# A change to a kernel

A Trainium2 kernel in Tile. Each change is traced through the code before it is run; then its result is given, and at the end why.

## The inputs

From the reference program:

~~~python
D_MODEL = 1024
BATCH = 1
SEQ = 256
DEPTH = 2
GRID_W = 64
CTX_LEN = 256
N_EVEN = (DEPTH + 1) // 2
N_ODD = DEPTH // 2
MOD_CHUNKS = 6
DN_HEADS = 4
DN_DK = 128
DN_DV = 128
DN_SHORT_CONV = 5
DN_CHUNK = 64
QK_W = DN_HEADS * DN_DK
V_W = DN_HEADS * DN_DV
QKV_W = 2 * QK_W + V_W
AB_W = 2 * 2 * DN_HEADS
Z_W = V_W
DN_W = V_W
FN_GROUPS = 4
FN_GROUP_W = 128
FN_W = FN_GROUPS * FN_GROUP_W
HYB_IN_W = QKV_W + AB_W + Z_W + FN_W
MIX_W = DN_W + FN_W
CONF_D = D_MODEL
CONF_K = 31
MOE_EXPERTS = 32
MOE_GROUPS = 8
EXPERTS_PER_GROUP = MOE_EXPERTS // MOE_GROUPS
MOE_GROUP_SCORE_K = 2
MOE_TOP_K = 2
MOE_FF = 512
NORM_EPS = 1e-6
POS_BASE = 10000.0
kernel_name = 'hybrid_deltanet_fnet_conformer_moe_dit'
_drawn_inputs = setup_inputs
def setup_inputs(seed: int = 0) -> dict:
    key = jax.random.key(seed)
    ks = jax.random.split(key, 28)
    f32 = jnp.float32
    d = D_MODEL
    def nrm(k, shape, scale):
        return jax.random.normal(k, shape, f32) * scale
    dt = jnp.exp(jax.random.uniform(ks[11], (N_EVEN, 2, DN_HEADS), f32, math.log(1e-3), math.log(1e-1)))
    return {
        'x': nrm(ks[0], (BATCH, SEQ, d), 1.0),
        'c': nrm(ks[1], (BATCH, d), 1.0),
        'ctx': nrm(ks[2], (BATCH, CTX_LEN, d), 1.0),
        'c_ctx': nrm(ks[3], (d,), 1.0),
        'ada_w': nrm(ks[4], (DEPTH, d, MOD_CHUNKS * d), 0.5 * d ** -0.5),
        'ada_b': nrm(ks[5], (DEPTH, MOD_CHUNKS * d), 0.02),
        'norm1_g': 1.0 + nrm(ks[6], (DEPTH, d), 0.05),
        'norm2_g': 1.0 + nrm(ks[7], (DEPTH, d), 0.05),
        'hyb_w_in': nrm(ks[8], (N_EVEN, d, HYB_IN_W), d ** -0.5),
        'dn_conv_w': nrm(ks[9], (N_EVEN, DN_SHORT_CONV, QKV_W), DN_SHORT_CONV ** -0.5),
        'dn_a_log': jnp.log(jax.random.uniform(ks[10], (N_EVEN, 2, DN_HEADS), f32, 1.0, 16.0)),
        'dn_dt_bias': dt + jnp.log(-jnp.expm1(-dt)),
        'dn_onorm_g': 1.0 + nrm(ks[12], (N_EVEN, DN_DV), 0.05),
        'hyb_w_out': nrm(ks[13], (N_EVEN, MIX_W, d), MIX_W ** -0.5),
        'conf_w1': nrm(ks[14], (N_ODD, d, 2 * CONF_D), d ** -0.5),
        'conf_b1': nrm(ks[15], (N_ODD, 2 * CONF_D), 0.02),
        'conf_dw_w': nrm(ks[16], (N_ODD, CONF_K, CONF_D), CONF_K ** -0.5),
        'conf_dw_b': nrm(ks[17], (N_ODD, CONF_D), 0.02),
        'conf_ln_g': 1.0 + nrm(ks[18], (N_ODD, CONF_D), 0.05),
        'conf_ln_b': nrm(ks[19], (N_ODD, CONF_D), 0.02),
        'conf_w2': nrm(ks[20], (N_ODD, CONF_D, d), CONF_D ** -0.5),
        'conf_b2': nrm(ks[21], (N_ODD, d), 0.02),
        'router_w': nrm(ks[22], (d, MOE_EXPERTS), d ** -0.5),
        'router_bias': nrm(ks[23], (MOE_EXPERTS,), 0.01),
        'moe_w_gate': nrm(ks[24], (DEPTH, MOE_EXPERTS, d, MOE_FF), d ** -0.5),
        'moe_w_up': nrm(ks[25], (DEPTH, MOE_EXPERTS, d, MOE_FF), d ** -0.5),
        'moe_w_down': nrm(ks[26], (DEPTH, MOE_EXPERTS, MOE_FF, d), MOE_FF ** -0.5),
        'final_g': 1.0 + nrm(ks[27], (d,), 0.05),
    }
def setup_inputs(seed=0):
    import zlib
    import numpy as np
    out = dict(_drawn_inputs(seed))
    spreads = {}
    factors = {'ctx': 2.998,
     'c_ctx': 4.466,
     'dn_onorm_g': 4.13,
     'conf_b1': 8.0,
     'conf_dw_b': 8.0,
     'conf_ln_g': 6.789,
     'conf_ln_b': 8.0,
     'conf_b2': 8.0}
    for name, (base, spread) in spreads.items():
        noise = np.random.default_rng([zlib.crc32(name.encode()), seed]).standard_normal(out[name].shape)
        drawn = base * np.exp(spread * noise) if base else spread * noise
        out[name] = jnp.asarray(drawn.astype(out[name].dtype))
    for name, factor in factors.items():
        out[name] = (out[name] * factor).astype(out[name].dtype)
    return out
~~~

## The kernel

This version passes the check below. Parts that the changes do not touch are left out, as marked.

~~~python
import math
from contextlib import ExitStack
import numpy as np
import concourse.bass as bass
import concourse.tile as tile
from concourse import mybir
F32 = mybir.dt.float32
I32 = mybir.dt.int32
AF = mybir.ActivationFunctionType
# ... lines 10 to 16 stand in the diff
T = 256
NH = 4
EPS = 1e-6
QSCALE = 128.0 ** -0.5
# ... lines 21 to 24 left out
def _layout(table, items):
    off = 0
    for name, n in items:
        table[name] = (off, off + n)
        off += n
    return off
LEVELS = (8, 16)
N_CM = _layout(CONST_COLS, [
    ("ident", 128), ("ones", 128), ("tlt", 128), ("slot", 128), ("fold", 128), ("sel2", 8), ("selab", 32),
    ("rank_l", 16), ("iota8", 8), ("pr", 16), ("pc", 256),
# ... lines 35 to 41 stand in the diff
    ("ada_b", 96), ("n1", 16), ("n2", 16), ("cw", 60), ("b1", 16), ("dww", 248), ("dwb", 8),
    ("lng", 8), ("lnb", 8), ("b2", 8), ("fin", 8),
])
N_ROW = _layout(ROW_COLS, [("rb", 32), ("alog", 8), ("dtb", 8), ("on", 128)])
def _consts():
    cm = np.zeros((P, N_CM), np.float32)
    cx = np.zeros((P, N_CX), np.float32)
    def put(name, a):
        c, tab = (cm, CONST_COLS) if name in CONST_COLS else (cx, MIX_COLS)
        lo, hi = tab[name]
        c[:, lo:hi] = np.asarray(a, np.float32).reshape(P, hi - lo)
    i = np.arange(P)
    r, q = i[:, None], i[None, :]
    same = (r // 64) == (q // 64)
    lt, gt, le, ge = (same & (r < q)), (same & (r > q)), (same & (r <= q)), (same & (r >= q))
    def two(f, b):
        return np.stack([f, b], 1)
# ... lines 59 to 63 left out
    put("ident", np.eye(P))
    put("lhs_d", two(gt, lt))
    put("rg_m", two(chunk(le), chunk(ge)))
    put("cum", two(le, ge))
    put("half", two(np.broadcast_to(r < 64, (P, P)), np.broadcast_to(r >= 64, (P, P))))
    put("strict", two(chunk(lt), chunk(gt)))
    put("incl", two(chunk(le), chunk(ge)) * QSCALE)
    a, b = (i % 32)[:, None], np.arange(32)[None, :]
    lev = []
    for s in LEVELS:
# ... lines 74 to 80 stand in the diff
    put("bd4", ((i % 32)[:, None] // 8) == np.arange(4)[None])
    put("tlt", r < q)
    put("ones", np.ones((P, P)))
    s2 = np.zeros((P, 8))
# ... lines 85 to 90 left out
    put("sel2", s2)
    put("selab", sab)
    t = np.arange(T)
    ang = 2 * np.pi * ((t[:, None] * t[None, :]) % T) / T
    put("cs", (np.cos(ang) / 16.0).reshape(2, P, T).transpose(1, 0, 2))
    put("ss", (np.sin(ang) / 16.0).reshape(2, P, T).transpose(1, 0, 2))
    angw = 2 * np.pi * ((i[:, None] * i[None, :]) % P) / P
    put("cw", np.cos(angw) / math.sqrt(128.0))
    put("sw", -np.sin(angw) / math.sqrt(128.0))
    put("slot", np.broadcast_to(i[None], (P, 128)))
    put("fold", (r == q % 64))
    ii, jj = np.arange(4)[:, None], np.arange(4)[None, :]
    put("rank_l", np.broadcast_to((jj < ii).reshape(1, 16), (P, 16)))
    put("iota8", np.broadcast_to(np.arange(8)[None] + 100.0, (P, 8)))
    quarter = D // 4
    omega = (1.0 / np.power(np.float32(10000.0), np.arange(quarter, dtype=np.float32) / np.float32(quarter))).astype(np.float32)
    def axis(n):
        an = np.arange(n, dtype=np.float32)[:, None] * omega[None, :]
        return np.concatenate([np.sin(an), np.cos(an)], -1)
    put("pr", axis(T // 64).T.reshape(4, P, 4).transpose(1, 0, 2))
    put("pc", axis(64).T.reshape(4, P, 64).transpose(1, 0, 2))
    return cm, cx
class Ring:
    def __init__(self, nc, plan):
        self.nc = nc
        self.plan = plan
        self.at = {}
        self.issued = 0
        self.queue = {}
        self.free = []
    def add(self, tiles):
        self.free = list(tiles) + self.free
        self.pump()
    def pump(self):
        while self.issued < len(self.plan):
            kind, src = self.plan[self.issued]
            if kind is None:
                self.nc.sync.dma_start(*src)
                self.issued += 1
                continue
            if not self.free:
                return
            t = self.free.pop(0)
            shp = list(src.shape)
            v = t if len(shp) == 2 else t.rearrange("p (a b) -> p a b", a=shp[1])
            self.nc.sync.dma_start(v, src)
            self.at[self.issued] = t
            self.queue.setdefault(kind, []).append(self.issued)
            self.issued += 1
    def can(self, kind, n):
        return len(self.queue.get(kind, ())) >= n
    def take(self, n, kind="w"):
        q = self.queue[kind]
        ids, self.queue[kind] = q[:n], q[n:]
        assert len(ids) == n
        return ids, [self.at[j] for j in ids]
    def done(self, ids):
        for i in ids:
            self.free.append(self.at.pop(i))
        self.pump()
    def state(self):
        return dict(self.at), self.issued, {k: list(v) for k, v in self.queue.items()}, list(self.free)
    def restore(self, st):
        self.at, self.issued, self.queue, self.free = dict(st[0]), st[1], {k: list(v) for k, v in st[2].items()}, list(st[3])
class Streams:
# ... lines 156 to 158 left out
    def add(self, gen, prio, ready=None):
        self.s.append([self.t if ready is None else ready, prio, len(self.s), gen])
    def run(self):
        while self.s:
            can = [x for x in self.s if x[0] <= self.t]
# ... lines 164 to 174 left out
def build(nc, tc, A, ctx, dbg=None):
    dbg = dbg or {}
    ve, se, ge, te = nc.vector, nc.scalar, nc.gpsimd, nc.tensor
    cst = ctx.enter_context(tc.tile_pool(name="cst", bufs=1))
    cm = cst.tile([P, N_CM], F32, name="cm")
    col = cst.tile([P, N_COL], F32, name="col")
    row = cst.tile([P, N_ROW], F32, name="row")
    xT = cst.tile([P, KT, T], F32, name="xT")
    cv = cst.tile([P, KT, 2], F32, name="cv")
    rw = cst.tile([P, KT, 32], F32, name="rw")
    mods = cst.tile([P, 2, 48], F32, name="mods")
    modc = cst.tile([P, 16], F32, name="modc")
    eps = cst.tile([P, 1], F32, name="eps")
    sil = cst.tile([P, KT, 62], F32, name="sil")
    cx = None
    def C(name, r=None, **kw):
        if name in CONST_COLS:
            lo, hi = CONST_COLS[name]
            v = cm[:, lo:hi]
        else:
            lo, hi = MIX_COLS[name]
            v = cx[:, lo:hi]
        return v.rearrange(r, **kw) if r else v
    def CC(name):
        lo, hi = COL_COLS[name]
        return col[:, lo:hi]
    def RR(name):
        lo, hi = ROW_COLS[name]
        return row[:, lo:hi]
    ident = C("ident")
    ones = C("ones")
    q = nc.sync
    q.dma_start(cv, A["cv"])
    q.dma_start(cm, A["cm"])
    q.dma_start(xT, A["xin"])
    q.dma_start(col, A["col"])
    ve.memset(eps, EPS)
    ge.memset(sil, 0.0)
    se.activation(sil[:, :, 30:32], cv, AF.Silu)
    def blk(ap, j):
        b = ap[:, 512 * j:512 * (j + 1)].rearrange("(k p) f -> p k f", p=P)
        return [b[:, 0:4], b[:, 4:8]]
    def rsqrt_bc(out, ps, scale):
        se.activation(out, ps, AF.Ln, bias=eps, scale=scale)
        se.activation(out, out, AF.Exp, scale=-0.5)
    def MOD(l, i):
        return mods[:, l, 8 * i:8 * i + 8]
    def wblk():
        ids, (a, b) = ring.take(2)
        va = a.rearrange("p (k f) -> p k f", k=4)
        vb = b.rearrange("p (k f) -> p k f", k=4)
        return ids, lambda k, lo, hi: (va if k < 4 else vb)[:, k % 4, lo:hi]
    def slots(name, n):
        pool = ctx.enter_context(tc.tile_pool(name=name, bufs=1, side=RIGHT, reuse_waits="tile"))
        return [pool.tile([P, 2048], F32, name=f"{name}_{i}") for i in range(n)]
    def expert_plan(l, e):
        out = []
        for w in (A["gate"], A["up"]):
            v = w[l, e].rearrange("(p k) f -> p (k f)", p=P)
            out += [v[:, 0:2048], v[:, 2048:4096]]
        for h in range(2):
            out.append(A["down"][l, e, 256 * h:256 * h + 256].rearrange("(k p) d -> p k d", p=P))
        return out
    with ExitStack() as c0:
        ma = c0.enter_context(tc.tile_pool(name="ma", bufs=1))
        h2 = c0.enter_context(tc.tile_pool(name="h2", bufs=2))
        pps = c0.enter_context(tc.tile_pool(name="pps", bufs=1, space=PSUM))
        cx = ma.tile([P, N_CX], F32, name="cx")
        wab = ma.tile([P, KT, 32], F32, name="wab")
# ... lines 244 to 266 stand in the diff
            add("w", expert_plan(0, e))
        for j in range(2):
            add("w", blk(A["conf_w1"], j) + blk(A["conf_w1"], j + 2))
        for j in range(2):
            add("w", blk(A["conf_w2"], j))
        for e in range(32):
# ... lines 273 to 278 stand in the diff
        vtm = ma.tile([P, NH, 4, 128], F32, name="vtm")
        ftm = ma.tile([P, 2, 512], F32, name="ftm")
# ... lines 281 to 293 stand in the diff
        cds = ma.tile([P, 2, 4, 8], F32, name="cds")
        sc4 = ma.tile([P, 4, NH, 8], F32, name="sc4")
        bp, necg, btl, qecg = (sc4[:, i] for i in range(4))
        ready = set()
# ... lines 298 to 311 stand in the diff
            for i in range(4):
                te.matmul(pm[:, 8 * i:8 * i + 8], sb[:, 128 * i:128 * i + 128], C("sel2"), start=True, stop=True)
            bias = CC("ada_b")[:, 0:16].rearrange("p (b i) -> p b i", i=4)
            src = pm[:, 0:32].rearrange("p (i b m) -> p b i m", i=4, m=2)
            ve.tensor_tensor(mods[:, 0, 0:16].rearrange("p (b i) -> p b i", i=4), src[:, :, :, 0], bias, op=ALU.add)
            ve.tensor_tensor(modc[:, 0:16].rearrange("p (b i) -> p b i", i=4), src[:, :, :, 1], bias, op=ALU.add)
# ... lines 318 to 343 stand in the diff
        def bt4(m, n=4):
            return m.unsqueeze(2).to_broadcast([m.shape[0], 2, n, m.shape[-1]])
        def hps(name):
            return pps.tile([P, 512], F32, name=name, tag="hd", bufs=4)
        def head(hd):
            dh = [slice(4 * d + hd, 4 * d + hd + 1) for d in range(2)]
            gv = gt_.rearrange("p t (d h) -> p d t h", d=2)[:, :, :, hd]
            bv = bt_.rearrange("p t (d h) -> p d t h", d=2)[:, :, :, hd]
            rg = h2.tile([P, 2, 4, 64], F32, name="rg", tag="A")
# ... lines 353 to 365 stand in the diff
                te.matmul(pkv[:, tt], kT[:, hd, 128 * tt:128 * tt + 128], kT[:, hd, 128 * tt:128 * tt + 128], start=True, stop=True)
            yield 1.4, 0.2
            pd = hps("pd")
            pdv = pd.rearrange("p (d t c) -> p d t c", d=2, t=4)
            for d in range(2):
                te.matmul(pd[:, 256 * d:256 * d + 256], C("lhs_d")[:, 128 * d:128 * d + 128], rg[:, d], start=True, stop=True)
# ... lines 372 to 386 stand in the diff
            ve.tensor_tensor(cmp_, C("d8").unsqueeze(1).to_broadcast([P, 8, 8]), cmp_, op=ALU.subtract)
            R = h2.tile([P, 8, 8, 8], F32, name="R", tag="A")
            ge.tensor_tensor(R, cmp_.unsqueeze(2).to_broadcast([P, 8, 8, 8]),
                             C("d8").unsqueeze(1).unsqueeze(3).to_broadcast([P, 8, 8, 8]), op=ALU.mult)
            yield 0.9, 7.0
            pA = hps("pA")
            te.matmul(pA, C("blk8"), R.rearrange("p s j c -> p (s j c)"), start=True, stop=True)
            pAv = pA.rearrange("p (d t j c) -> p d t j c", d=2, t=4, j=8)
            U8 = h2.tile([P, 2, 4, 8], F32, name="U8", tag="H")
            ve.tensor_copy(U8.rearrange("p d t c -> p (d t) c"), C("d8").unsqueeze(1).to_broadcast([P, 8, 8]))
            sub = h2.tile([P, 2, 4, 8], F32, name="sub", tag="I")
            for i in range(1, 8):
                for d in range(2):
                    c = i if d == 0 else 7 - i
                    js = slice(0, c + 1) if d == 0 else slice(c, 8)
                    ve.tensor_tensor(sub[:, d, :, js], pAv[:, d, :, js, c], U8[:, d, :, js], op=ALU.mult)
# ... lines 403 to 466 stand in the diff
                yield 0.0, 0.5
            pq = hps("pq")
            pqv = pq[:, 0:256].rearrange("p (t c) -> p t c", t=2)
            for tt in range(2):
                te.matmul(pqv[:, tt], kT[:, hd, 256 + 128 * tt:384 + 128 * tt], qT[:, hd, 128 * tt:128 * tt + 128], start=True, stop=True)
            Pm = h2.tile([P, 2, 2, 64], F32, name="Pm", tag=f"N{hd}", bufs=1)
            for hf in range(2):
                rs = slice(64 * hf, 64 * hf + 64)
                ve.tensor_tensor(Pm[rs], pqv[rs, :, rs].unsqueeze(1).to_broadcast([64, 2, 2, 64]), dI[rs], op=ALU.mult)
            yield 0.5, 0.1
            St = None
            for st in range(8):
                info = []
                for d in range(2):
                    g = st if d == 0 else ((3 - st) if st < 4 else (11 - st))
                    info.append((d, g, g // 2, slice(64 * (g % 2), 64 * (g % 2) + 64)))
                isx = st >= 4
                r_ = h2.tile([P, 128], F32, name="r_", tag=f"r{hd}", bufs=1)
                if st == 0:
                    for d, g, tt, rs in info:
                        ge.tensor_copy(r_[rs], vtm[rs, hd, tt])
                else:
                    px = hps("px")
                    for d, g, tt, rs in info:
                        te.matmul(px[rs, 0:128], kT[:, hd, 64 * g:64 * g + 64], St[:, d], start=True, stop=True)
                    for d, g, tt, rs in info:
                        ve.scalar_tensor_tensor(r_[rs], px[rs, 0:128], necg[rs, hd, st:st + 1], vtm[rs, hd, tt], op0=ALU.mult, op1=ALU.add)
                yield 0.35, 0.75
                pw = hps("pw")
                for d, g, tt, rs in info:
                    te.matmul(pw[rs, 0:128], U[rs, 4 * d + tt, :], r_[rs], start=True, stop=True)
                vn = h2.tile([P, 128], F32, name="vn", tag=f"vn{hd}", bufs=1)
                vt2 = h2.tile([P, 128], F32, name="vt2", tag=f"vt{hd}", bufs=1)
                if st < 7:
                    ve.tensor_scalar(vt2, pw[:, 0:128], btl[:, hd, st:st + 1], None, op0=ALU.mult)
                if isx:
                    se.activation(vn, pw[:, 0:128], AF.Copy, scale=bp[:, hd, st:st + 1])
                yield 0.35, 0.5
                So = St
                if st < 7:
# ... lines 507 to 513 stand in the diff
                        for d, g, tt, rs in info:
                            ve.scalar_tensor_tensor(Sn[:, d], St[:, d], cds[:, g % 2, tt, dh[d]], pS[:, 128 * d:128 * d + 128], op0=ALU.mult, op1=ALU.add)
                    St = Sn
                if isx:
                    po = hps("po")
                    for d, g, tt, rs in info:
                        te.matmul(po[rs, 0:128], Pm[rs, d, tt - 2, :], vn[rs], start=True, stop=True)
                    for d, g, tt, rs in info:
                        te.matmul(po[rs, 128:256], qT[:, hd, 64 * g - 256:64 * g - 192], So[:, d], start=True, stop=True)
                    o2 = h2.tile([P, 128], F32, name="o2", tag=f"o{hd}", bufs=1)
                    se.copy(o2, po[:, 0:128])
                    for d, g, tt, rs in info:
                        dst = onum[rs, tt - 2, 128 * hd:128 * hd + 128]
                        if st >= 6:
                            ge.tensor_tensor(o2[rs], o2[rs], dst, op=ALU.add)
                        ve.scalar_tensor_tensor(dst, po[rs, 128:256], qecg[rs, hd, st:st + 1], o2[rs], op0=ALU.mult, op1=ALU.add)
                yield (1.2 if isx else 0.6), 0.75
            ready.add(("o", hd))
        def bulk():
            c9 = ExitStack()
            pj = c9.enter_context(tc.tile_pool(name="pj", bufs=2))
            cid, (xc,) = ring.take(1)
            xc = xc.rearrange("p (k t) -> p k t", k=KT)
            for k in range(KT):
                xk = xT[:, k, :].rearrange("p (r c) -> p r c", c=64)
                if k < 4:
                    pos = C("pr")[:, 4 * k:4 * k + 4].unsqueeze(2).to_broadcast([P, 4, 64])
                else:
                    pos = C("pc")[:, 64 * (k - 4):64 * (k - 3)].unsqueeze(1).to_broadcast([P, 4, 64])
# ... lines 543 to 551 left out
            rsqrt_bc(rstd, ps, 1.0 / D)
            h = pj.tile([P, KT, 512], F32, name="h", bufs=1)
            for k in range(KT):
                for s in range(2):
                    sl = slice(256 * s, 256 * s + 256)
# ... lines 557 to 579 left out
            def gates_a():
                pab2 = pps.tile([P, 512], F32, name="pab2", tag="ada")
                for tt in range(4):
                    te.matmul(pab2[:, 16 * tt:16 * tt + 16], abs_[:, 128 * tt:128 * tt + 128], C("selab")[:, 0:16], start=True, stop=True)
                ab = ma.tile([P, 4, 16], F32, name="ab")
                ve.tensor_copy(ab, pab2[:, 0:64].rearrange("p (a b) -> p a b", a=4))
                ea = ma.tile([P, 8], F32, name="ea")
                sp = ma.tile([P, 4, 8], F32, name="sp")
                sp2 = ma.tile([P, 4, 8], F32, name="sp2")
                se.activation(bt_, ab[:, :, 8:16], AF.Sigmoid)
                se.activation(ea, RR("alog"), AF.Exp)
                ve.tensor_tensor(sp, ab[:, :, 0:8], RR("dtb").unsqueeze(1).to_broadcast([P, 4, 8]), op=ALU.add)
# ... lines 592 to 597 left out
                ve.scalar_tensor_tensor(gt_, sp, -1.0, ea.unsqueeze(1).to_broadcast([P, 4, 8]), op0=ALU.mult, op1=ALU.mult)
            def gates_b():
                gps = pps.tile([P, 512], F32, name="gps", tag="ada")
                cum = C("cum", "p (d c) -> p d c", d=2)
                tail = C("lhs_d", "p (d c) -> p d c", d=2)
                half = C("half", "p (d c) -> p d c", d=2)
# ... lines 604 to 606 left out
                for hf in range(2):
                    te.matmul(gps[:, 64 + 32 * hf:96 + 32 * hf], half[:, hf], gt_, start=True, stop=True)
                ecum = ma.tile([P, 2, 4, 8], F32, name="ecum")
# ... lines 610 to 617 left out
                for hf in range(2):
                    rs = slice(64 * hf, 64 * hf + 64)
                    for i in range(4):
                        ve.tensor_copy(sc4[rs, i, :, hf::2].rearrange("p h s -> p s h"), quad[rs, i, :, 0:4])
                        for tp in range(2):
                            s0_ = 2 * (1 - tp) + (1 - hf)
                            ve.tensor_copy(sc4[rs, i, :, s0_:s0_ + 5:4].rearrange("p h s -> p s h"), quad[rs, i, tp::2, 4:8])
            def conv(dst, ps_, tile_i, nseg):
                w5 = CC("cw").rearrange("p (j m) -> p j m", j=5)[:, :, tile_i]
                d3 = dst.rearrange("p (s t) -> p s t", s=nseg)
                p3 = ps_.rearrange("p (s t) -> p s t", s=nseg)
                se.activation(d3, p3, AF.Copy, scale=w5[:, 2:3])
                for j in (0, 1, 3, 4):
                    o = j - 2
                    a, b = max(0, -o), 256 - max(0, o)
                    ve.scalar_tensor_tensor(d3[:, :, a:b], p3[:, :, a + o:b + o], w5[:, j:j + 1], d3[:, :, a:b], op0=ALU.mult, op1=ALU.add)
            def l2(dst, n):
                sq = pj.tile([P, 512], F32, name="sql", tag="sq")
                se.activation(sq[:, 0:n], dst, AF.Square)
                ps_ = pps.tile([P, 512], F32, name="l2ps", tag="ada")
                te.matmul(ps_[:, 0:n], ones, sq[:, 0:n], start=True, stop=True)
                rs_ = pj.tile([P, 512], F32, name="l2r", tag="rstd", bufs=1)
# ... lines 640 to 656 stand in the diff
                    gates_a()
# ... lines 658 to 667 stand in the diff
                    S.add(head(1), 1)
                vT = pj.tile([P, 512], F32, name="vT", tag="vT", bufs=1)
                conv(vT, pp, 8 + hd, 2)
                se.activation(vT, vT, AF.Silu)
                yield 8.0, 4.0
                pt = pps.tile([P, 512], F32, name="ptv", tag="bulk", bufs=3)
                for tt in range(4):
# ... lines 675 to 701 stand in the diff
            cs2, ss2 = C("cs", "p (t c) -> p t c", t=2), C("ss", "p (t c) -> p t c", t=2)
            for g in range(4):
                pf = pps.tile([P, 512], F32, name="pf", tag="bulk", bufs=3)
                for i, m in enumerate((cs2, ss2)):
# ... lines 706 to 708 left out
                se.copy(gf, pf)
                yield 1.8, 0.6
                pf2 = pps.tile([P, 512], F32, name="pf2", tag="bulk", bufs=3)
                te.matmul(pf2[:, 0:256], C("cw"), gf[:, 0:256], start=True, stop=False)
                te.matmul(pf2[:, 0:256], C("sw"), gf[:, 256:512], start=False, stop=True)
                se.copy(mix[:, 4 + g, :], pf2[:, 0:256])
# ... lines 715 to 722 stand in the diff
                first, last = kt == 4, kt == NH - 1
                for kk in range(KT):
                    w = ws[kk // 4].rearrange("p (k f) -> p k f", k=4)[:, kt % 4, 128 * (kk % 4):128 * (kk % 4) + 128]
                    te.matmul(po[kk // 2][:, 256 * (kk % 2):256 * (kk % 2) + 256], w, mix[:, kt, :],
                              start=first and kk % 2 == 0, stop=last, skip_group_check=True)
            while not ring.can("w", 2):
                yield 0.0, 1.0
            ids, ws = ring.take(2)
            for kt in range(4, 8):
                out_k(kt, ws)
                yield 3.5, 0.0
            ring.done(ids)
            while not ring.can("w", 2):
                yield 0.0, 1.0
            ids, ws = ring.take(2)
            ssq = ma.tile([P, NH, 2], F32, name="ssq_o")
            for hd in range(NH):
                while ("o", hd) not in ready:
                    yield 0.0, 0.5
                for tt in range(2):
                    osq = h2.tile([P, 128], F32, name="osq", tag=f"r{hd}", bufs=1)
                    se.activation(osq, onum[:, tt, 128 * hd:128 * hd + 128], AF.Square, accum_out=ssq[:, hd, tt:tt + 1])
# ... lines 745 to 748 left out
                yield 0.0, 2.5
                pt = hps("pto")
                for tt in range(2):
                    te.transpose(pt[:, 128 * tt:128 * tt + 128], onum[:, tt, 128 * hd:128 * hd + 128], ident)
                se.copy(mix[:, hd, :], pt[:, 0:256])
                yield 0.1, 0.5
                out_k(hd, ws)
                yield 3.5, 0.0
            ring.done(ids)
            for kk in range(KT):
                ve.scalar_tensor_tensor(xT[:, kk, :], po[kk // 2][:, 256 * (kk % 2):256 * (kk % 2) + 256], MOD(0, 2)[:, kk:kk + 1], xT[:, kk, :], op0=ALU.mult, op1=ALU.add)
            yield 0.0, 0.0
        S.add(bulk(), 9)
        S.run()
    if "x1" in dbg:
        q.dma_start(A["x1"], xT)
        return
    ring.add(slots("rb", NR2))
    def moe(l):
        with ExitStack() as c1:
            mp = c1.enter_context(tc.tile_pool(name=f"mp{l}", bufs=1))
            pg = c1.enter_context(tc.tile_pool(name=f"pg{l}", bufs=2, space=PSUM))
# ... lines 771 to 774 left out
            with ExitStack() as c2:
# ... lines 776 to 800 left out
                for tt in range(2):
                    for hk in range(2):
                        pt = pg.tile([P, 512], F32, name="ptt", tag="gu", bufs=4)
                        for k in range(4):
                            te.transpose(pt[:, 128 * k:128 * k + 128], tT[:, 4 * hk + k, 128 * tt:128 * tt + 128], ident)
                        dst = ttok[:, tt].rearrange("t (k p) -> t p k", k=8)[:, 64 * hk:64 * hk + 64, :]
# ... lines 807 to 912 left out
            def down(us, hid, y, n, first, last):
                pt = pg.tile([P, 512], F32, name="pth", tag="tr")
# ... lines 915 to 935 left out
            def group(g, n, more):
# ... lines 937 to 962 left out
                for j in range(4):
                    ids, us = ring.take(6)
# ... lines 965 to 983 left out
            for g in range(8):
                rv = nc.values_load(cnt[0:1, g:g + 1], min_val=0, max_val=256)
                st = ring.state()
# ... lines 987 to 999 left out
    with ExitStack() as c3:
        wk1 = c3.enter_context(tc.tile_pool(name="wk1", bufs=1))
        s1 = c3.enter_context(tc.tile_pool(name="s1", bufs=2))
        pc = c3.enter_context(tc.tile_pool(name="pc", bufs=4, space=PSUM))
# ... lines 1004 to 1019 left out
        b1 = CC("b1")
        for jb in range(2):
            vid, wv = wblk()
            gid, wg = wblk()
            for i in range(4):
                kt = 4 * jb + i
                pu = pc.tile([P, 512], F32, name="pu1", tag="pu")
# ... lines 1027 to 1055 left out
        for jb in range(2):
            ids, w = wblk()
            for i in range(4):
                kk = 4 * jb + i
                pu = pc.tile([P, 512], F32, name="pu1", tag="pu")
# ... lines 1061 to 1085 left out
def host_arrays(i):
# ... lines 1087 to 1104 left out
    row = np.zeros((P, N_ROW), f)
# ... lines 1106 to 1119 left out
def kernel(**inputs):
# ... lines 1121 to 1124 left out
    A = {n: nc.dram_tensor(n, a.shape, mybir.dt.from_np(a.dtype), kind="ExternalInput").ap() for n, a in arrays.items()}
    A["y"] = nc.dram_tensor("y", (P, KT, T), F32, kind="ExternalOutput").ap()
# ... lines 1127 to 1132 left out
~~~

## The check

Each version is built for the chip and then run in the instruction-level simulator with its race detector on. The run must end, and the outputs must be finite and agree with the reference within bounds. A version can fail by a data race, a semaphore race, a deadlock, NaN or inf, wrong values, a read of memory that it has not written, or a refusal by the build. The simulator fills memory that was never written with NaN and refuses most reads of bytes that still belong to an earlier tile. Tile gives a tile its slot at its first write; tiles of one tag take their slots in the order in which the code first writes them, while other ready work may be reordered; a deadlock over slots is found when the kernel is built.

## Change 1, to the kernel above

~~~diff
--- before.py
+++ after.py
@@ -10,7 +10,8 @@
 ALU = mybir.AluOpType
 PSUM = bass.MemoryType.PSUM
 RIGHT = "right"
-NR1, NRX, NR2 = 4, 3, 10
+ADA_LAT = 2.6
+NR1, NRX, NR2 = 3, 3, 10
 P = 128
 D = 1024
 KT = 8
@@ -35,7 +36,7 @@
 ])
 N_CX = _layout(MIX_COLS, [
     ("lhs_d", 256), ("rg_m", 128), ("cum", 256), ("half", 256), ("strict", 128), ("incl", 128),
-    ("lev", 64 * len(LEVELS)), ("bd8", 64), ("blk8", 128), ("d8", 8), ("bd4", 4),
+    ("lev", 256 * len(LEVELS)), ("diag", 128), ("off", 128), ("bd8", 64), ("blk8", 128), ("d8", 8), ("bd4", 4),
     ("cs", 512), ("ss", 512), ("cw", 128), ("sw", 128),
 ])
 N_COL = _layout(COL_COLS, [
@@ -74,7 +75,11 @@
         low = ((a // (2 * s)) == (b // (2 * s))) & ((a // s) % 2 == 1) & ((b // s) % 2 == 0)
         up = ((a // (2 * s)) == (b // (2 * s))) & ((a // s) % 2 == 0) & ((b // s) % 2 == 1)
         lev.append(two(low, up))
-    put("lev", np.stack(lev, 1))
+    blk = i // 32
+    own = (blk[:, None, None] == np.arange(4)[None, :, None])
+    put("lev", np.stack([np.stack([(m[:, d][:, None, :] & own).reshape(P, P) for d in range(2)], 1) for m in lev], 1))
+    put("diag", blk[:, None] == blk[None, :])
+    put("off", (blk[:, None] ^ 1) == blk[None, :])
     put("bd8", ((i % 64)[:, None] // 8) == (np.arange(64)[None] // 8))
     put("blk8", (r // 8) == (q // 8))
     put("d8", (i % 8)[:, None] == np.arange(8)[None])
@@ -244,23 +249,19 @@
         ge.memset(wab, 0.0)
         wi = A["hyb_w_in"]
         sbc = ma.tile([P, D], F32, name="sbc")
-        def adat(l, jp):
-            r0 = (0 if l == 0 else 4096) + 256 * jp
-            return A["ada_t"][r0:r0 + 256].rearrange("(j p) c -> p j c", p=P)
         plan = []
         def add(kind, units):
             plan.extend((kind, u) for u in units)
+        def blk2(ap, j):
+            return [ap[:, 512 * j + 256 * u:512 * j + 256 * u + 256].rearrange("(k p) f -> p k f", p=P) for u in range(2)]
         add("w", [A["ctxin"]])
         for j in range(4):
             add("w", blk(A["ada_a"], j))
-        add(None, [(cx, A["cx"]), (row, A["row"]), (rw, A["rw"]), (sbc, A["cbc"]),
-                   (wab[:, :, 0:16], wi[:, 1536:1552].rearrange("(k p) f -> p k f", p=P))])
-        n_ada = [(0, j) for j in range(16)] + [(1, j) for j in range(24)]
-        def add_a(n):
-            add("a", [adat(*n_ada.pop(0)) for _ in range(n)])
-        for src, n in ((blk(wi, 1), 1), (blk(wi, 2), 2), (blk(wi, 0), 5), (blk(wi[:, 2064:], 0), 6), (blk(wi[:, 1552:], 0), 26)):
+        add(None, [(sbc, A["cbc"]), (row, A["row"]), (wab[:, :, 0:16], wi[:, 1536:1552].rearrange("(k p) f -> p k f", p=P))])
+        add("w", blk2(wi, 1))
+        add(None, [(cx, A["cx"]), (rw, A["rw"])])
+        for src in (blk2(wi, 2), blk2(wi, 0), blk2(wi[:, 2064:], 0), blk2(wi[:, 1552:], 0)):
             add("w", src)
-            add_a(n)
         wo = [blk(A["hyb_w_out"], j) for j in range(2)]
         add("w", [wo[0][1], wo[1][1], wo[0][0], wo[1][0]])
         for e in range(32):
@@ -273,6 +274,8 @@
             add("w", expert_plan(1, e))
         ring = Ring(nc, plan)
         ring.add(slots("ra", NR1))
+        (at,) = slots("rc", 1)
+        aring = Ring(nc, [("a", A["ada_t"][128 * j:128 * j + 128]) for j in range(80)])
         S = Streams()
         kT = ma.tile([P, NH, 512], F32, name="kT")
         qT = ma.tile([P, NH, 256], F32, name="qT")
@@ -281,13 +284,8 @@
         ztm = ma.tile([P, 2, 512], F32, name="ztm")
         onum = ma.tile([P, 2, 512], F32, name="onum")
         mix = ma.tile([P, KT, 256], F32, name="mix")
-        kzb = [ma.tile([P, 2, 4, 128], F32, name=f"kz{i}") for i in range(NH)]
-        for i in range(NH):
-            ge.memset(kzb[i][64:128, 0], 0.0)
-            ge.memset(kzb[i][0:64, 1], 0.0)
+        ktm = ma.tile([P, NH, 4, 128], F32, name="ktm")
         Ub = [ma.tile([P, 8, 64], F32, name=f"Ub{i}") for i in range(NH)]
-        for i in range(NH):
-            ge.memset(Ub[i], 0.0)
         gt_ = ma.tile([P, 4, 8], F32, name="gt_")
         bt_ = ma.tile([P, 4, 8], F32, name="bt_")
         quad = ma.tile([P, 4, 4, 8], F32, name="quad")
@@ -298,14 +296,14 @@
         def ada_first(pool):
             pa = pps.tile([P, 512], F32, name="pa", tag="ada")
             for bi in range(4):
-                ids, w = wblk()
                 for r in range(2):
+                    ids, (w,) = ring.take(1)
+                    w = w.rearrange("p (k f) -> p k f", k=4)
                     for g in range(4):
-                        k = 2 * g + r
-                        te.matmul(pa[32 * g:32 * g + 32, :], sil[:, k, 30 - 2 * bi:62 - 2 * bi], w(k, 0, 512),
+                        te.matmul(pa[32 * g:32 * g + 32, :], sil[:, 4 * r + g, 30 - 2 * bi:62 - 2 * bi], w[:, g],
                                   start=(bi == 0 and r == 0), stop=(bi == 3 and r == 1))
-                ring.done(ids)
-                yield 2.0, 0.0
+                    ring.done(ids)
+                    yield 1.0, 1.9
             sb = pool.tile([P, 512], F32, name="adasb", tag="rstd", bufs=1)
             se.copy(sb, pa)
             pm = pps.tile([P, 512], F32, name="pm", tag="ada")
@@ -318,26 +316,22 @@
             yield 1.2, 0.5
         def ada_rest():
             se.activation(sbc, sbc, AF.Silu)
-            for n in range(40):
-                while not ring.can("a", 1):
-                    yield 0.0, 1.0
-                l, jp = (0, n) if n < 16 else (1, n - 16)
-                ids, (w,) = ring.take(1, "a")
-                for i in range(2):
-                    j = (16 if l == 0 else 0) + 2 * jp + i
-                    if n % 3 == 2:
-                        pr = w[:, D * i:D * i + D]
-                        ge.tensor_tensor(pr, w[:, D * i:D * i + D], sbc, op=ALU.mult)
-                        se.activation(pr, pr, AF.Copy, accum_out=mods[:, l, j:j + 1])
-                    else:
-                        jk = w[:, D * i:D * i + D]
-                        ve.scalar_tensor_tensor(jk, w[:, D * i:D * i + D], 1.0, sbc, op0=ALU.mult, op1=ALU.mult, accum_out=mods[:, l, j:j + 1])
-                ring.done(ids)
-                yield 0.0, 4.0
-            ve.tensor_tensor(mods[:, 0, 16:48], mods[:, 0, 16:48], CC("ada_b")[:, 16:48], op=ALU.add)
+            aring.add([at[:, 0:1024], at[:, 1024:2048]])
+            for n in range(80):
+                l, j = (0, 16 + n) if n < 32 else (1, n - 32)
+                ids, (w,) = aring.take(1, "a")
+                if n % 3 == 2:
+                    ge.tensor_tensor(w, w, sbc, op=ALU.mult)
+                    se.activation(w, w, AF.Copy, accum_out=mods[:, l, j:j + 1])
+                else:
+                    ve.scalar_tensor_tensor(w, w, 1.0, sbc, op0=ALU.mult, op1=ALU.mult, accum_out=mods[:, l, j:j + 1])
+                aring.done(ids)
+                if n == 7:
+                    ve.tensor_tensor(mods[:, 0, 16:24], mods[:, 0, 16:24], CC("ada_b")[:, 16:24], op=ALU.add)
+                yield 0.0, ADA_LAT
+            ve.tensor_tensor(mods[:, 0, 24:48], mods[:, 0, 24:48], CC("ada_b")[:, 24:48], op=ALU.add)
             ve.tensor_tensor(mods[:, 1], mods[:, 1], CC("ada_b")[:, 48:96], op=ALU.add)
-            ready.add("mods")
-        lev = C("lev", "p (l d c) -> p l d c", l=len(LEVELS), d=2)
+        lev = C("lev", "p (l d b c) -> p l d b c", l=len(LEVELS), d=2, b=4)
         rgm = C("rg_m", "p (d c) -> p d c", d=2)
         stm = C("strict", "p (d c) -> p d c", d=2)
         icm = C("incl", "p (d c) -> p d c", d=2)
@@ -353,13 +347,11 @@
             ge.tensor_tensor(rg, gv.unsqueeze(3).to_broadcast([P, 2, 4, 64]), bt4(rgm), op=ALU.mult)
             mb = h2.tile([P, 2, 4, 64], F32, name="mb", tag="B")
             ge.tensor_tensor(mb, bv.unsqueeze(3).to_broadcast([P, 2, 4, 64]), bt4(stm), op=ALU.mult)
-            kz = kzb[hd]
+            kz = ktm[:, hd]
             pt = hps("ptk")
             for tt in range(4):
                 te.transpose(pt[:, 128 * tt:128 * tt + 128], kT[:, hd, 128 * tt:128 * tt + 128], ident)
-            for hf in range(2):
-                rs = slice(64 * hf, 64 * hf + 64)
-                se.copy(kz[rs, hf], pt[rs, :].rearrange("p (a b) -> p a b", a=4))
+            se.copy(kz, pt.rearrange("p (a b) -> p a b", a=4))
             pk = hps("pk")
             pkv = pk.rearrange("p (t c) -> p t c", t=4)
             for tt in range(4):
@@ -372,15 +364,14 @@
             dec = h2.tile([P, 2, 4, 64], F32, name="dec", tag="C")
             se.activation(dec, pdv, AF.Exp)
             dI = h2.tile([P, 2, 2, 64], F32, name="dI", tag=f"D{hd}", bufs=1)
-            dS = h2.tile([P, 2, 4, 64], F32, name="dS", tag="E")
-            ge.tensor_tensor(dS, dec, mb, op=ALU.mult)
+            AT = mb
+            ge.tensor_tensor(AT, dec, mb, op=ALU.mult)
             ge.tensor_tensor(dI, dec[:, :, 2:4], bt4(icm, 2), op=ALU.mult)
-            AT = h2.tile([P, 2, 4, 64], F32, name="AT", tag="F")
             for hf in range(2):
                 rs = slice(64 * hf, 64 * hf + 64)
-                ve.tensor_tensor(AT[rs], pkv[rs, :, rs].unsqueeze(1).to_broadcast([64, 2, 4, 64]), dS[rs], op=ALU.mult)
+                ve.tensor_tensor(AT[rs], pkv[rs, :, rs].unsqueeze(1).to_broadcast([64, 2, 4, 64]), AT[rs], op=ALU.mult)
             A8 = AT.rearrange("p d t c -> p (d t) c")
-            tmp = h2.tile([P, 8, 64], F32, name="tmp", tag="B")
+            tmp = h2.tile([P, 8, 64], F32, name="tmp", tag="C")
             ge.tensor_tensor(tmp, A8, C("bd8").unsqueeze(1).to_broadcast([P, 8, 64]), op=ALU.mult)
             cmp_ = h2.tile([P, 8, 8], F32, name="cmp_", tag="G")
             ve.tensor_reduce(cmp_, tmp.rearrange("p s (b c) -> p s c b", b=8), axis=mybir.AxisListType.X, op=ALU.add)
@@ -403,64 +394,58 @@
                     ve.tensor_reduce(U8[:, d, :, c], sub[:, d, :, js], axis=mybir.AxisListType.X, op=ALU.add)
             Uc = h2.tile([P, 8, 32], F32, name="Uc", tag="J")
             Tc = h2.tile([P, 8, 32], F32, name="Tc", tag="K")
-            Vc = h2.tile([P, 8, 32], F32, name="Vc", tag="L")
+            while "inv" in ready:
+                yield 0.0, 0.2
+            ready.add("inv")
+            Ad = h2.tile([P, 8, 2, 64], F32, name="Ad", tag="X", bufs=1)
+            Ao = h2.tile([P, 8, 2, 64], F32, name="Ao", tag="Y", bufs=1)
+            for dst, m in ((Ad, "diag"), (Ao, "off")):
+                ge.tensor_tensor(dst, A8.unsqueeze(2).to_broadcast([P, 8, 2, 64]),
+                                 C(m, "p (h c) -> p h c", h=2).unsqueeze(1).to_broadcast([P, 8, 2, 64]), op=ALU.mult)
+            Vx = h2.tile([P, 8, 4, 32], F32, name="Vx", tag="Z", bufs=1)
             ve.tensor_tensor(Uc.rearrange("p s (b c) -> p s b c", b=4),
                              U8.rearrange("p d t c -> p (d t) c").unsqueeze(2).to_broadcast([P, 8, 4, 8]),
                              C("bd4").unsqueeze(1).unsqueeze(3).to_broadcast([P, 8, 4, 8]), op=ALU.mult)
             ve.transpose(Tc.rearrange("p s c -> p (s c)"), Uc.rearrange("p s c -> p (s c)"))
             yield 0.9, 4.5
+            def wide(name):
+                return hps(name)[:, 0:256].rearrange("p (s c) -> p s c", s=8)
             for li in range(len(LEVELS)):
-                pv = hps("pv")
-                pvv = pv[:, 0:256].rearrange("p (s c) -> p s c", s=8)
+                pv = wide("pv")
                 for st in range(8):
-                    for b in range(4):
-                        rs = slice(32 * b, 32 * b + 32)
-                        cs_ = slice(32 * (b % 2), 32 * (b % 2) + 32)
-                        te.matmul(pvv[rs, st], A8[rs, st, cs_], Tc[rs, st, :], start=True, stop=True)
-                ve.tensor_tensor(Vc.rearrange("p (d t) c -> p d t c", d=2), pvv.rearrange("p (d t) c -> p d t c", d=2),
-                                 bt4(lev[:, li]), op=ALU.mult)
-                yield 2.3, 0.6
-                pu = hps("pu")
-                puv = pu[:, 0:256].rearrange("p (s c) -> p s c", s=8)
+                    te.matmul(pv[:, st], Ad[:, st], Tc[:, st], start=True, stop=True)
+                for d in range(2):
+                    ve.tensor_tensor(Vx[:, 4 * d:4 * d + 4], pv[:, 4 * d:4 * d + 4].unsqueeze(2).to_broadcast([P, 4, 4, 32]),
+                                     lev[:, li, d].unsqueeze(1).to_broadcast([P, 4, 4, 32]), op=ALU.mult)
+                yield 0.6, 1.3
+                pu = wide("pu")
                 for st in range(8):
-                    for b in range(4):
-                        rs = slice(32 * b, 32 * b + 32)
-                        te.matmul(puv[rs, st], Vc[rs, st, :], Uc[rs, st, :], start=True, stop=True)
-                ve.tensor_tensor(Uc, Uc, puv, op=ALU.subtract)
+                    te.matmul(pu[:, st], Vx[:, st], Uc[:, st], start=True, stop=True)
+                ve.tensor_tensor(Uc, Uc, pu, op=ALU.subtract)
                 ve.transpose(Tc.rearrange("p s c -> p (s c)"), Uc.rearrange("p s c -> p (s c)"))
-                yield 2.3, 0.9
-            def pair(s, hf):
-                b0, b1 = 2 * hf, 2 * hf + 1
-                return (b0, b1) if s < 4 else (b1, b0)
+                yield 0.6, 0.9
             U = Ub[hd]
             for b in range(4):
                 rs = slice(32 * b, 32 * b + 32)
                 ge.tensor_copy(U[rs, :, 32 * (b % 2):32 * (b % 2) + 32], Uc[rs])
-            pv = hps("pv")
-            pvv = pv[:, 0:256].rearrange("p (s c) -> p s c", s=8)
+            pv = wide("pv")
             for st in range(8):
-                for hf in range(2):
-                    b0, b1 = pair(st, hf)
-                    r0, r1 = slice(32 * b0, 32 * b0 + 32), slice(32 * b1, 32 * b1 + 32)
-                    te.matmul(pvv[r1, st], A8[r0, st, 32 * (b1 % 2):32 * (b1 % 2) + 32], Tc[r0, st, :], start=True, stop=True)
+                te.matmul(pv[:, st], Ao[:, st], Tc[:, st], start=True, stop=True)
+            ve.tensor_tensor(Vx, pv.unsqueeze(2).to_broadcast([P, 8, 4, 32]),
+                             C("off", "p (b c) -> p b c", b=4).unsqueeze(1).to_broadcast([P, 8, 4, 32]), op=ALU.mult)
+            yield 0.6, 1.3
+            pu = wide("pu")
+            for st in range(8):
+                te.matmul(pu[:, st], Vx[:, st], Uc[:, st], start=True, stop=True)
             for b in range(4):
                 rs = slice(32 * b, 32 * b + 32)
-                ds = slice(0, 4) if b % 2 == 1 else slice(4, 8)
-                ve.tensor_copy(Vc[rs, ds, :], pvv[rs, ds, :])
-            yield 1.2, 0.7
-            pu = hps("pu")
-            puv = pu[:, 0:256].rearrange("p (s c) -> p s c", s=8)
-            for st in range(8):
-                for hf in range(2):
-                    b0, b1 = pair(st, hf)
-                    r0, r1 = slice(32 * b0, 32 * b0 + 32), slice(32 * b1, 32 * b1 + 32)
-                    te.matmul(puv[r0, st], Vc[r1, st, :], Uc[r1, st, :], start=True, stop=True)
-            for b in range(4):
-                rs = slice(32 * b, 32 * b + 32)
-                ds = slice(0, 4) if b % 2 == 0 else slice(4, 8)
                 o = 32 * (1 - b % 2)
-                ve.tensor_scalar(U[rs, ds, o:o + 32], puv[rs, ds, :], -1.0, None, op0=ALU.mult)
-            yield 1.2, 0.8
+                if b < 2:
+                    ve.tensor_scalar(U[rs, :, o:o + 32], pu[rs], -1.0, None, op0=ALU.mult)
+                else:
+                    se.activation(U[rs, :, o:o + 32], pu[rs], AF.Copy, scale=-1.0)
+            yield 0.6, 0.8
+            ready.remove("inv")
             if hd + 2 < NH:
                 S.add(head(hd + 2), hd + 2)
             while ("q", hd) not in ready or ("v", hd) not in ready:
@@ -507,7 +492,7 @@
                     pS = hps("pS")
                     Sn = h2.tile([P, 2, 128], F32, name="Sn", tag=f"S{hd}")
                     for d, g, tt, rs in info:
-                        te.matmul(pS[:, 128 * d:128 * d + 128], kz[:, g % 2, tt], vt2, start=True, stop=True)
+                        te.matmul(pS[:, 128 * d:128 * d + 128], kz[rs, tt], vt2[rs], start=True, stop=True)
                     if st == 0:
                         se.copy(Sn, pS[:, 0:256].rearrange("p (d c) -> p d c", d=2))
                     else:
@@ -640,17 +625,22 @@
                 rsqrt_bc(rs_[:, 0:n], ps_[:, 0:n], 1.0)
                 ve.tensor_tensor(dst, dst, rs_[:, 0:n], op=ALU.mult)
             def wnext():
-                while not ring.can("w", 2):
+                while not ring.can("w", 1):
                     yield 0.0, 1.0
-                return wblk()
+                ids, (w,) = ring.take(1)
+                return ids, w.rearrange("p (k f) -> p k f", k=KT)
             def proj_head(w, hd, n):
                 pp = pps.tile([P, 512], F32, name="pp", tag="bulk", bufs=3)
+                o = 128 * (hd % 2)
                 for k in range(KT):
-                    te.matmul(pp[:, 0:n], w(k, 128 * hd, 128 * hd + 128), h[:, k, 512 - n:512], start=k == 0, stop=k == KT - 1)
+                    te.matmul(pp[:, 0:n], w[:, k, o:o + 128], h[:, k, 512 - n:512], start=k == 0, stop=k == KT - 1)
                 return pp
-            ids, w = yield from wnext()
             for hd in range(NH):
+                if hd % 2 == 0:
+                    ids, w = yield from wnext()
                 pp = proj_head(w, hd, 512)
+                if hd % 2 == 1:
+                    ring.done(ids)
                 conv(kT[:, hd], pp, 4 + hd, 2)
                 se.activation(kT[:, hd], kT[:, hd], AF.Silu)
                 if hd == 0:
@@ -658,10 +648,12 @@
                 if hd == 1:
                     gates_b()
                 yield 7.0, 0.0
-            ring.done(ids)
-            ids, w = yield from wnext()
             for hd in range(NH):
+                if hd % 2 == 0:
+                    ids, w = yield from wnext()
                 pp = proj_head(w, hd, 512)
+                if hd % 2 == 1:
+                    ring.done(ids)
                 l2(kT[:, hd], 512)
                 if hd == 1:
                     S.add(head(0), 0)
@@ -675,27 +667,29 @@
                     te.transpose(pt[:, 128 * tt:128 * tt + 128], vT[:, 128 * tt:128 * tt + 128], ident)
                 se.copy(vtm[:, hd], pt.rearrange("p (a b) -> p a b", a=4))
                 ready.add(("v", hd))
-            ring.done(ids)
-            ids, w = yield from wnext()
             for hd in range(NH):
+                if hd % 2 == 0:
+                    ids, w = yield from wnext()
                 pp = proj_head(w, hd, 256)
+                if hd % 2 == 1:
+                    ring.done(ids)
                 conv(qT[:, hd], pp[:, 0:256], hd, 1)
                 se.activation(qT[:, hd], qT[:, hd], AF.Silu)
                 yield 3.5, 0.0
-            ring.done(ids)
             for hd in range(NH):
                 l2(qT[:, hd], 256)
                 ready.add(("q", hd))
             yield 2.0, 0.0
             for dst, fn in ((ftm, AF.Copy), (ztm, AF.Silu)):
-                ids, w = yield from wnext()
-                for tt in range(2):
+                for u in range(2):
+                    ids, w = yield from wnext()
                     pp = pps.tile([P, 512], F32, name="pp", tag="bulk", bufs=3)
-                    for k in range(KT):
-                        te.matmul(pp, h[:, k, 256 + 128 * tt:384 + 128 * tt], w(k, 0, 512), start=k == 0, stop=k == KT - 1)
-                    se.activation(dst[:, tt], pp, fn)
-                    yield 7.0, 0.0
-                ring.done(ids)
+                    for tt in range(2):
+                        for k in range(KT):
+                            te.matmul(pp[:, 256 * tt:256 * tt + 256], h[:, k, 256 + 128 * tt:384 + 128 * tt], w[:, k], start=k == 0, stop=k == KT - 1)
+                        yield 3.5, 0.0
+                    se.activation(dst[:, :, 256 * u:256 * u + 256], pp.rearrange("p (t f) -> p t f", t=2), fn)
+                    ring.done(ids)
             for tt in range(2):
                 zz = ztm[:, tt].rearrange("p (h c) -> p h c", h=NH)
                 ge.tensor_tensor(zz, zz, RR("on").unsqueeze(1).to_broadcast([P, NH, 128]), op=ALU.mult)
@@ -715,8 +709,6 @@
                 yield 0.9, 0.0
             c9.close()
             ring.add(slots("rx", NRX))
-            while "mods" not in ready:
-                yield 0.0, 1.0
             po = [pps.tile([P, 512], F32, name=f"po{i}", tag="bulk", bufs=3) for i in range(3)]
             po.append(pps.tile([P, 512], F32, name="po3", tag="ada"))
             def out_k(kt, ws):
~~~

### Trace

1. Hunks in order.
- Constants: `ADA_LAT` added, `NR1` 4 to 3.
- `lev` becomes 256 columns per level; `diag` and `off` (128 each) added to `cx`.
- Plan: `blk2` units of [P, 8, 256]; the "a" units leave `ring`.
- New slot `at` (pool "rc") and `aring` over 80 blocks of `ada_t`.
- `kzb` and its memsets replaced by `ktm`; the `Ub` memsets removed.
- `ada_first` takes one slot per `r`; contraction index `4 * r + g`.
- `ada_rest` uses two halves of `at`; bias of `mods[:, 0, 16:24]` added at `n == 7`; the "mods" flag removed.
- `head`: `kz = ktm[:, hd]`, one copy; `AT = mb` (tag B), `tmp` to tag C.
- Inverse: flag "inv", tiles `Ad`, `Ao`, `Vx` (tags X, Y, Z, bufs 1), full 128-row matmuls; `U` off-diagonal blocks written whole.
- `pS` matmuls read `kz[rs, tt]` and `vt2[rs]`.
- Projections take one slot per two heads; `ftm`/`ztm` in 256-column halves.
- The wait on "mods" before `po` removed.

2. `ada_first`. `blk` gives halves `b[:, 0:4]` and `b[:, 4:8]`, so slot `r`, index `g` is k-tile `4 * r + g`, matching `sil[:, 4 * r + g, ...]`. Each quadrant of `pa` gets `start` once, at `bi == 0, r == 0`. With three slots, each take needs one. The ring keeps up.

3. Projections. `blk2(wi, 1)` unit u covers columns 512 + 256u onward; head 2 uses unit 1 with `o = 0`, head 3 with `o = 128`. That is columns 768 and 896, correct. In `ftm`/`ztm`, group `tt = 0` fills `pp[:, 0:256]` through k = 7 before `tt = 1` starts. The second start clears bits only, and nothing adds to the first half afterwards. `dst[:, :, 256u:256u+256]` is [P, 2, 256], as is the source view.

4. `ada_rest`. Block n covers `ada_t` rows 128n onward: n < 32 gives rows 0 to 4095 for layer 0, j = 16 + n; n = 32 starts at row 4096, layer 1, j = 0; n = 79 gives j = 47. This equals the old mapping. Both halves of `at` are written by DMA before any read.

5. Does the removed "mods" wait let `MOD(0, 2)` be read early? `MOD(0, 2)` is `mods[:, 0, 16:24]`, complete after the add at `n == 7`, about 8 × 2.6 units after the stream starts. The reader follows all heads and `out_k`, far later in stream time. The whole stream lasts about 80 × 2.6 = 208 units, and `S.run()` loops `while self.s`, so later readers in `moe` are traced after it. The line that adds `ada_rest` is left out.

6. Tags. `mb` keeps tag B as `AT` until `Ad` and `Ao` are built; `tmp` shares tag C with `dec`, two slots. Head 0 writes `dec` and `tmp` with no yield between them in the printed lines, filling both slots. Head 1's `dec` takes the slot of head 0's `dec`, whose readers (`AT`, `dI`) need nothing from head 1. Head 1's `tmp` needs head 0's `tensor_reduce`, also free of head 1. Tag B holds one `AT` per live head, and `head(hd + 2)` is added only after head `hd` has built `Ad` and `Ao`. Tags X, Y and Z are serialised by "inv", removed after the last read of `Vx`. No cycle shows.

7. Inverse levels. `Ad[p, st, 64h + c] = A8[p, st, c] * diag[p, 64h + c]` is nonzero only for `(64h + c) // 32 == p // 32`. For p = 40: h = 0, c in 32..63, the old `cs_` for b = 1. For p = 70: h = 1, c in 0..31, the old b = 2. The full matmul reproduces the four block products. `lev[:, li, d]` is [P, 4, 32], nonzero only in the block of p, so `Vx` is block-diagonal and `pu` matches. The eight matmuls write disjoint columns as full-row tiles with `start=True, stop=True`; nothing accumulates.

8. Last level. `off` is nonzero for `blk(m) == blk(p) ^ 1`. For st < 4, block 0 rows times columns 32..63 give `pv` rows 32..63, as `pair` did. The reverse block (rows 32..63, columns 0..31) of `A8` is zero by the `strict` mask `chunk(lt)`, so `pv` rows 0..31 are zero. Then `pu` rows 0..31 carry the old product and rows 32..63 are zero. For st ≥ 4 the roles swap. `U[rs, :, o:o + 32]` is now written for all eight `st`, and the `ge.tensor_copy` writes the other 32 columns. Every byte of `U` is written, which covers the removed memset.

9. `pu` is read by VectorE for b = 0, 1 and by ScalarE for b = 2, 3. These are different quadrants and different engines, on one tile that Tile orders by bank. No collision here.

10. `pS` values. The old operand was zero outside half `g % 2`, so restricting the contraction to `rs` gives the same product. `ktm[:, hd]` is fully written by `se.copy` first. Both operands start at the same partition, 0 or 64.

11. `pS` bank. Do the two matmuls of one step collide? At st = 0: d = 0 has g = 0, `rs` = 0:64; d = 1 has g = 3, `rs` = 64:128. At st = 3: g = 3 and 0, so 64:128 and 0:64. At st = 6: g = 6 and 5, so 0:64 and 64:128. The two always sit in different row tiles. Outputs are `pS[:, 0:128]` and `pS[:, 128:256]`: all 128 partitions, bytes 0–511 and 512–1023 of one 2 KiB bank. The matmuls are neighbours on TensorE and share no data, so only queue order lies between them. The Trainium skill, "PSUM — Partial Sum Buffer", states that different row tiles may not access one bank at once, that software must synchronise them, and that such writes into one bank and quadrant raise a collision. The Trainium skill, "TensorE: Matmul & The Clock Gate", states that matmuls in different row groups run concurrently, a few nanoseconds apart, so start order does not separate them. Here all four quadrants are shared.

12. Is the same pattern in the passing code? `pw[rs, 0:128]` and `po[rs, 0:128]` use different row tiles but write partitions `rs`, hence different quadrants. In the old `pvv[r1, st]` matmuls, on the last-level pair, st = 3, hf = 1 wrote quadrant 3 from rows 64..95, and st = 4, hf = 0 wrote quadrant 0 from rows 32..63. Quadrant 0 had no earlier writer in that tile, so no quadrant ever had two row tiles. The old `pS` used full 128-row operands. The shared quadrant is new.

13. Space. Per partition, `kzb` 16 KiB and tags E, F, L (4 + 4 + 2 KiB) go; `ktm` 8 KiB, X, Y, Z 12 KiB and `cx` growth of 640 × 4 = 2560 bytes come; ring slots are level. Net use falls.

14. Weighing. Values, tags and space close in steps 2 to 10 and 13. Step 11 stands on every schedule, at st = 0 of head 0. The forecast is a PSUM bank conflict on `pS`, reported as a data race. A refusal by the build for the same pair is the second possibility, and early reading of `mods` is remote.

Verdict before the run: it fails with a data race (chance of passing: 17 in 100).

### Result

The version failed with a data race.

~~~text
PsumBankConflict: PSUM bank conflict (core 0): PE WRITE(pS_945) and the earlier PE WRITE(pS_945) both use PSUM bank 7, partitions 0-31, and nothing orders them: the earlier instruction is PE instruction #304 and engine PE is only synchronized with PE instructions through #287. PSUM collision: two Tensor Engine matmuls from different row tiles (stationary operands at SBUF partitions 0 and 64, tiling mode 64x128) write the same PSUM bank quadrant (partitions 0-127 and 0-127) without ordering. The PE array runs different row tiles of one tiling mode concurrently; on trn2 this is NRT error 1004 (PSUM_COLLISION) at 4 or more fp32 columns per matmul and silently wrong sums at 1-2 columns.
Prior Instruction I-947 :  PE Matmult wait:S[DVE_49]>=246 out=[dt.float32@pS_945_set:[[512, 128], [1, 128]]] in=[dt.float32@vt2_932_set:[[128, 64], [1, 128]], dt.float32@ktm_108_set:[[2048, 64], [1, 128]]] start_tensor_calc=True stop_tensor_calc=True tile_size=(64, 128) tile_position=(0, 0) 
Current Instruction I-948 :  PE Matmult out=[dt.float32@pS_945_set+128:[[512, 128], [1, 128]]] in=[dt.float32@vt2_932_set+8192:[[128, 64], [1, 128]], dt.float32@ktm_108_set+131200:[[2048, 64], [1, 128]]] start_tensor_calc=True stop_tensor_calc=True tile_size=(64, 128) tile_position=(64, 0)  update:S[PE_49]+=4
~~~

## Trying a fix

Step 11 found this fault: I-947 and I-948 are the `kz[rs, tt]`, `vt2[rs]` matmuls, row tiles at SBUF partitions 0 and 64, both writing `pS_945` in bank 7; synchronization reaches only #287, not instruction #304. Each row tile needs its own PSUM tile.

~~~diff
--- before.py
+++ after.py
@@ -490,13 +490,12 @@
                 So = St
                 if st < 7:
-                    pS = hps("pS")
                     Sn = h2.tile([P, 2, 128], F32, name="Sn", tag=f"S{hd}")
                     for d, g, tt, rs in info:
-                        te.matmul(pS[:, 128 * d:128 * d + 128], kz[rs, tt], vt2[rs], start=True, stop=True)
-                    if st == 0:
-                        se.copy(Sn, pS[:, 0:256].rearrange("p (d c) -> p d c", d=2))
-                    else:
-                        for d, g, tt, rs in info:
-                            ve.scalar_tensor_tensor(Sn[:, d], St[:, d], cds[:, g % 2, tt, dh[d]], pS[:, 128 * d:128 * d + 128], op0=ALU.mult, op1=ALU.add)
+                        pS = hps("pS")
+                        te.matmul(pS[:, 0:128], kz[rs, tt], vt2[rs], start=True, stop=True)
+                        if st == 0:
+                            se.copy(Sn[:, d], pS[:, 0:128])
+                        else:
+                            ve.scalar_tensor_tensor(Sn[:, d], St[:, d], cds[:, g % 2, tt, dh[d]], pS[:, 0:128], op0=ALU.mult, op1=ALU.add)
                     St = Sn
                 if isx:
~~~

Each direction now has its own `pS` tile, so live row tiles use different banks, and a reused bank waits for its last reader. Each tile is read before the next is requested in code order, so tag "hd" with its four slots needs no more live tiles than before, and PSUM space is unchanged. The sums are the same. The remaining risk is a fault after this first scan step, in the new ring or in the removed "mods" wait. Chance of passing: 85 in 100.

The patched version passed the check.

The run confirms the separate tiles: the patched version passed in the simulator, and was not run on a chip. The patch cures the fault, since the row tiles may still overlap, now in different banks. It gives up the single `pS` tile, so each step with `st < 7` takes two turns of tag "hd" for `pS` where it took one, and the single `se.copy` at `st == 0`. The printed lines show no other place to mend.

## Why change 1 failed

The deciding rule comes from the Trainium skill, "PSUM — Partial Sum Buffer": software must order writes from different row tiles of one tiling mode into one bank and quadrant, even at disjoint columns. Before the change, `kz[:, g % 2, tt]` and `vt2` spanned 128 rows, so both directions used one row tile and queue order was enough. A chip would be harmed: by the skill, such matmuls at 4 or more fp32 columns raise error 1004, and these have 128.

The trace in hindsight. Step 11 decided it. The result settles step 14's second possibility: the build accepted the pair and the simulator caught it.

Step 12 holds on a recount: in the old last-level `pvv`, quadrants 1 and 3 are written for `st < 4` and quadrants 0 and 2 for `st >= 4`, each from one row tile.

Step 5 rested on the left-out line that adds `ada_rest`; the patched version keeps that code. Step 8 assumed the left-out `chunk`.

To carry over. When a change narrows matmul operands from 128 rows to partition slices such as `rs`, list the start partition and the output bank and quadrants of neighbouring matmuls. Different row tiles of one tiling mode that write one bank and quadrant without ordering can collide even at disjoint columns.
